# A change to a kernel

A Trainium2 kernel in raw Bass. Each change is traced through the code before it is run; then its result is given, and at the end why.

## The inputs

From the reference program:

~~~python
D_MODEL = 1024
BATCH = 1
SEQ = 256
DEPTH = 2
D_FF = 2816
A_HEADS = 8
A_KV_HEADS = 2
A_HEAD_DIM = 64
WINDOW = 128
A_BLOCK = 128
B_HEADS = 4
B_KEY_DIM = 128
B_VAL_DIM = 128
B_CHUNK = 64
C_HEADS = 16
C_Q_RANK = 256
C_KV_RANK = 256
C_NOPE = 64
C_ROPE = 32
C_V = 64
C_QBLOCK = 128
ROPE_THETA = 10000.0
LN_EPS = 1e-5
RMS_EPS = 1e-6
DEEPNORM_ALPHA = (2 * DEPTH) ** 0.25
DEEPNORM_BETA = (8 * DEPTH) ** -0.25
N_EVEN = (DEPTH + 1) // 2
N_ODD = DEPTH // 2
N_SUB = 3
A_Q_W = A_HEADS * A_HEAD_DIM
A_KV_W = A_KV_HEADS * A_HEAD_DIM
B_K_W = B_HEADS * B_KEY_DIM
B_V_W = B_HEADS * B_VAL_DIM
HYB_SPLITS = (A_Q_W, A_KV_W, A_KV_W, B_K_W, B_K_W, B_K_W, B_V_W, B_V_W)
HYB_IN = sum(HYB_SPLITS)
HYB_OUT = A_Q_W + B_V_W
MLA_DOWN = C_Q_RANK + C_KV_RANK + C_ROPE
F32 = jnp.float32
kernel_name = 'hybrid_swa_hgrn2_mla_macaron_deepnorm_adaln'
_drawn_inputs = setup_inputs
def setup_inputs(seed: int = 0) -> dict:
    key = jax.random.key(seed)
    ks = jax.random.split(key, 24)
    nrm = lambda k, shape, s: jax.random.normal(k, shape, F32) * s
    d = D_MODEL
    return {
        'x': nrm(ks[0], (BATCH, SEQ, d), 1.0),
        'c': nrm(ks[1], (BATCH, d), 1.0),
        'positions': jnp.broadcast_to(jnp.arange(SEQ, dtype=jnp.int32), (BATCH, SEQ)),
        'ada_w': nrm(ks[2], (DEPTH, d, N_SUB * 3 * d), 0.1 * d ** -0.5),
        'ada_b': nrm(ks[3], (DEPTH, N_SUB * 3 * d), 0.01),
        'ln_g': 1.0 + nrm(ks[4], (DEPTH, N_SUB, d), 0.01),
        'ln_b': nrm(ks[5], (DEPTH, N_SUB, d), 0.01),
        'ffn_w_gate': nrm(ks[6], (DEPTH, 2, d, D_FF), d ** -0.5),
        'ffn_w_up': nrm(ks[7], (DEPTH, 2, d, D_FF), d ** -0.5),
        'ffn_w_down': nrm(ks[8], (DEPTH, 2, D_FF, d), DEEPNORM_BETA * D_FF ** -0.5),
        'hyb_w_in': nrm(ks[9], (N_EVEN, d, HYB_IN), d ** -0.5),
        'hyb_w_out': nrm(ks[10], (N_EVEN, HYB_OUT, d), DEEPNORM_BETA * HYB_OUT ** -0.5),
        'attn_sink': nrm(ks[11], (N_EVEN, A_HEADS), 0.5),
        'hgrn_lb_logits': nrm(ks[12], (DEPTH + 1, B_K_W), 0.1),
        'hgrn_norm_w': 1.0 + nrm(ks[13], (N_EVEN, B_HEADS, B_VAL_DIM), 0.01),
        'mla_w_down': nrm(ks[14], (N_ODD, d, MLA_DOWN), d ** -0.5),
        'mla_q_norm': 1.0 + nrm(ks[15], (N_ODD, C_Q_RANK), 0.01),
        'mla_kv_norm': 1.0 + nrm(ks[16], (N_ODD, C_KV_RANK), 0.01),
        'mla_w_uq': nrm(ks[17], (N_ODD, C_Q_RANK, C_HEADS * (C_NOPE + C_ROPE)), C_Q_RANK ** -0.5),
        'mla_w_ukv': nrm(ks[18], (N_ODD, C_KV_RANK, C_HEADS * (C_NOPE + C_V)), C_KV_RANK ** -0.5),
        'mla_w_out': nrm(ks[19], (N_ODD, C_HEADS * C_V, d), DEEPNORM_BETA * (C_HEADS * C_V) ** -0.5),
    }
def setup_inputs(seed=0):
    import zlib
    import numpy as np
    out = dict(_drawn_inputs(seed))
    spreads = {}
    factors = {'ada_b': 6.899,
     'attn_sink': 8.0,
     'hgrn_lb_logits': 8.0,
     'hgrn_norm_w': 8.0,
     'mla_q_norm': 8.0,
     'mla_kv_norm': 8.0}
    for name, (base, spread) in spreads.items():
        noise = np.random.default_rng([zlib.crc32(name.encode()), seed]).standard_normal(out[name].shape)
        drawn = base * np.exp(spread * noise) if base else spread * noise
        out[name] = jnp.asarray(drawn.astype(out[name].dtype))
    for name, factor in factors.items():
        out[name] = (out[name] * factor).astype(out[name].dtype)
    return out
~~~

## The kernel

This version passes the check below. Parts that the changes do not touch are left out, as marked.

~~~python
import math
from contextlib import ExitStack
import numpy as np
import concourse.bass as bass
from concourse import mybir
F32 = mybir.dt.float32
F32R = mybir.dt.float32r
I32 = mybir.dt.int32
ALU = mybir.AluOpType
ACT = mybir.ActivationFunctionType
AX = mybir.AxisListType
P = 128
D = 1024
SEQ = 256
DFF = 2816
KD = D // P
NT = SEQ // P
CW = 256
NCH = DFF // CW
DEPTH = 2
N_SUB = 3
ALPHA = (2 * DEPTH) ** 0.25
LN_EPS = 1e-5
RMS_EPS = 1e-6
TWO_PI = (6.28125, 0.001935005187988281, 3.019916033e-07)
RING = 6
RAW = 3
SLOT = 2048
ADA_RING = 4
ADA_W = 1024
PIECES = KD * 3
def build(nc, A, out):
# ... lines 33 to 38 left out
    ALL_SLOTS = base[-1]
    ffn_units = [2 * NCH * sum(k == "ffn" for k, _, _ in subs[:s]) for s in range(len(subs) + 1)]
    with ExitStack() as ctx:
        def sb(name, shape, dt=F32):
            return ctx.enter_context(nc.sbuf_tensor(name, shape, dt))
        def sem(name):
            return ctx.enter_context(nc.semaphore(name))
# ... lines 46 to 54 left out
        arena = sb("arena", [P, 11264])
# ... lines 56 to 80 left out
        tri = arena[:, 4096:4864].rearrange("p (d m n) -> p d m n", d=2, m=3)
        hg_gate = arena[:, 10240:11264].rearrange("p (t n) -> p t n", t=NT)
        k_dup = arena[:, 4864:5376].rearrange("p (t g n) -> p t g n", t=NT, g=2)
        qa = arena[:, 5376:6400].rearrange("p (t n) -> p t n", t=NT)
        win_s = arena[:, 4864:5892].rearrange("p (b a n) -> p b a n", b=2, a=2)
        va = arena[:, 6400:6656].rearrange("p (t n) -> p t n", t=NT)
        kT = arena[:, 6656:7168].rearrange("p (g n) -> p g n", g=2)
        qT = arena[:, 7168:8192].rearrange("p (h n) -> p h n", h=4)
        dist = arena[:, 8192:8704].rearrange("p (t n) -> p t n", t=NT)
        win_pT = arena[:, 8704:9728].rearrange("p (b n) -> p b n", b=2)
        norm_row = arena[:, 9728:10240]
        lb_rows = arena[:, 10240:11264].rearrange("p (v n) -> p v n", v=2)
        lb_logits = arena[:, 6656:8192].rearrange("p (v n) -> p v n", v=3)
        lb_tmp = arena[:, 8704:9216]
        pos_row = arena[:, 9216:9472].bitcast(I32)
        logf = (arena[:, 4864:5376], arena[:, 9728:10240],
                spare_row[:, 0:512], spare_row[:, 512:1024])
        hexp = arena[:, 5376:7424].rearrange("p (m n) -> p m n", m=4)
        hexpT = arena[:, 7424:8960].rearrange("p (m n) -> p m n", m=3)
        hA = arena[:, 8960:9216].rearrange("p (h n) -> p h n", h=4)
        hS = arena[:, 9216:10240].rearrange("p (d n) -> p d n", d=2)
        c_nat = arena[:, 0:1024].rearrange("p (t n) -> p t n", t=NT)
        c_tmp = arena[:, 1024:2048].rearrange("p (t n) -> p t n", t=NT)
        q_nat = arena[:, 2048:2816].rearrange("p (t h n) -> p t h n", t=NT, h=4)
        k_nat = arena[:, 4096:4864].rearrange("p (t h n) -> p t h n", t=NT, h=4)
        v_nat = arena[:, 0:1024].rearrange("p (b t n) -> p b t n", b=2, t=NT)
# ... lines 107 to 127 left out
        banks = [ctx.enter_context(nc.psum_tensor(f"bank{i}", [P, 512], F32)) for i in range(8)]
        Y = [[banks[0], banks[1]], [banks[2], banks[3]]]
        G = [banks[4], banks[5]]
        T = [banks[6], banks[7]]
# ... lines 132 to 162 left out
        n_ready = sem("n_ready")
        n_tr = sem("n_tr")
        hf_act = sem("hf_act")
        hf_dve = sem("hf_dve")
        h_hi_ready = sem("h_hi_ready")
        h_ready = sem("h_ready")
        pool_step = sem("pool_step")
        ln_rows_in = sem("ln_rows_in")
        x_ready = sem("x_ready")
        out_done = sem("out_done")
        mix_in = sem("mix_in")
        lb_exp = sem("lb_exp")
        lb_pre = sem("lb_pre")
        lb_done = sem("lb_done")
        diff_ready = sem("diff_ready")
        dist_abs = sem("dist_abs")
        dist_ready = sem("dist_ready")
        tri_ready = sem("tri_ready")
        proj_done = sem("proj_done")
        proj_read = sem("proj_read")
        qk_tr = sem("qk_tr")
        qk_act = sem("qk_act")
        qk_dve = sem("qk_dve")
        s_done = sem("s_done")
        s_max = sem("s_max")
        s_exp = sem("s_exp")
# ... lines 189 to 240 left out
                    if subs[n][0] == "ffn":
                        break
                    n += 1
                ada_plan[s] = nxt
        def fin_of(s, c0):
            n = c0 // 5 - 1
            return ada_plan[s][n] if 0 <= n < len(ada_plan[s]) else None
        HG = [(512, 256), (0, 512), (1280, 512), (1792, 512), (768, 512), (2304, 512), (2816, 512)]
        HG_SLOT = [0, 1, 3, 5, 7, 9, 11]
        HOUT = 13
        def hybrid_plan():
            yield from (("enter", 0), ("proj", (0, 0)), ("enter", 1), ("proj", (0, 1)), ("proj", (1, 0)),
                        ("lb", 0), ("proj", (1, 1)), ("qk", 0))
            pieces = [(g, t) for g in range(2, 7) for t in range(NT)]
            for n, piece in enumerate(pieces):
                yield "proj", piece
                yield from attention_step(n, 8)
                if n == 4:
                    yield "sig", 0
            yield "owin", 0
            yield "owin", 1
            yield "log", 0
            yield from (("cum", 0), ("prod", 0), ("turn", 0))
            for n in range(4):
                if n < 3:
                    yield from (("cum", n + 1), ("prod", n + 1))
                yield "chain", n
                if n < 3:
                    yield "turn", n + 1
            yield from (("out", (0, 0)), ("out", (1, 0)), ("hnorm", 0), ("hnorm", 1), ("out", (0, 1)),
                        ("out", (1, 1)), ("out", (2, 0)), ("out", (3, 0)), ("out", (2, 1)), ("out", (3, 1)))
        M_SLOT = {"c": 0, "kr": 2, "uq": 3, "ukv": 4}
        MOUT = 11
        A0, P0, O0, R0 = 8, 14, 4, 2
        MLA_SCALE = 96 ** -0.5
# ... lines 276 to 293 left out
        def mla_piece(stage, m):
            g, t = m
            return {"c": 0, "kr": 2, "uq": 4 + 4 * g, "ukv": 6 + 4 * g}[stage] + t
        def mla_bank(stage, t):
            return banks[t + 2 if stage == "kr" else t]
        def mla_split(stage, m):
            if stage == "owin":
                return [16] if m == (0, 0) else []
            if stage == "out":
                return [17] if m == (0, 1) else []
            g, t = m if isinstance(m, tuple) else (0, m)
            return {("cn", 0): [3], ("cn", 1): [4], ("kr", 1): [5], ("cT", 0): [6], ("cT", 1): [7], ("uq", 1): [8 + 2 * g],
                    ("ukv", 1): [9 + 2 * g]}.get((stage, t), [])
        def mla_width(n):
            return 256 if n == 2 else (768, 1024)[(n + 1) % 2] if 3 <= n < MOUT else SLOT
        def slot_size(j):
            for s, (kind, _, _) in enumerate(subs):
                if kind == "mla" and base[s] <= j < base[s + 1]:
                    return mla_width(j - base[s])
            return SLOT
        def attention_step(n, units):
            for stage, m in (("S", n), ("P", n - 1), ("V", n - 2)):
                if 0 <= m < units:
                    yield stage, m
        def dS_index(m, jj):
            return 2 * m + jj if m < 2 else (4 + m - 2 if jj == 0 else None)
        def dS_before(m):
            return (0, 2, 4, 5)[m]
        def S_last(m, jj):
            return {(0, 1): 1, (1, 1): 3, (2, 0): 2, (3, 0): 4}[m, jj]
        HSTEP = [(0, 0), (1, 1), (0, 1), (1, 0)]
        FIRST = 2 * KD
        def first_piece(a):
            v, k = divmod(a, KD)
            return k, slice(v * D, (v + 1) * D), acc[:, v * D:(v + 1) * D] if v < 2 else acc_gate0
        def gate_base(s):
            return (2, 0)[s] if s < 2 else 2 * s
        class Count:
            def __init__(self, eng, s):
                self.eng, self.s, self.n = eng, s, 0
            def __call__(self, ins):
                ins.then_inc(self.s, 1)
                self.n += 1
            def wait(self):
                self.eng.wait_ge(self.s, self.n)
        def entry_banks(s, t):
            return Y[t] if subs[s][0] == "ffn" else (G[t], T[t])
        def turned(k):
            n = k // 4 * 2 + k % 2
            return slice(n * P, (n + 1) * P)
        def ffn_walk(eng, s, body):
            body(0, 0, None)
            for first, loop in ((1, 0), (6, 1)):
                with eng.Fori(0, 2) as i:
                    body(first, i, loop)
                    body(first + 1, i, loop)
                body(first + 4, 0, None)
        block = ctx.enter_context(nc.Block())
        @block.sync
        def _(sp):
            def load(j0, i, parts):
                if not (isinstance(i, int)) or j0 >= RAW:
                    j = j0 - RAW
                    sp.wait_ge(lo_ready[j % RING], j // RING + 1 + i)
                for dst, src in parts(w_raw[:, j0 % RAW, :]):
                    sp.dma_start(dst, src).then_inc(raw_full[j0 % RAW], 16)
            def block(w, rows, cols, width):
                def parts(raw):
                    k = (rows[1] - rows[0]) // P
                    v = raw[:, 0:k * width].rearrange("p (k n) -> p k n", k=k)
                    for h in range(2):
                        yield (v[:, h * k // 2:(h + 1) * k // 2, :],
                               w[rows[0] + h * k // 2 * P:rows[0] + (h + 1) * k // 2 * P, cols:cols + width]
                               .rearrange("(k p) n -> p k n", p=P))
                return parts
            def ffn_slot(l, half, kind, c):
                def parts(raw):
                    if kind < 2:
                        v = raw.rearrange("p (k n) -> p k n", k=4)
                        for n, w in enumerate((A["ffn_w_gate"], A["ffn_w_up"])):
                            yield (v[:, :, n * CW:(n + 1) * CW],
                                   w[l, half, kind * 512:kind * 512 + 512, bass.ds(c * CW, CW)]
                                   .rearrange("(k p) n -> p k n", p=P))
                    else:
                        for q in range(2):
                            yield (raw[:, q * D:(q + 1) * D],
                                   A["ffn_w_down"][l, half, bass.ds(c * CW + q * P, P), :])
# ... lines 381 to 387 left out
            for s, (kind, l, half) in enumerate(subs):
                if kind == "ffn":
                    def body(c0, i, loop):
                        for q in range(3):
                            load(base[s] + 3 * c0 + q, i, ffn_slot(l, half, q, c0 + 2 * i))
# ... lines 393 to 408 left out
                if kind == "hyb":
                    win = A["hyb_w_in"][0]
                    def mixer_inputs():
                        sp.wait_ge(x_ready, 2 * s)
                        sp.dma_start(lb_logits, A["hgrn_lb_logits"].rearrange("(o a) n -> o a n", o=1)
                                     .broadcast_to([P, 3, 512])).then_inc(mix_in, 16)
                        sp.dma_start(pos_row, A["positions"].broadcast_to([P, SEQ])).then_inc(mix_in, 16)
                        with nc.allow_non_contiguous_dma(reason="256 words"):
                            sp.dma_start(pos_col[:, :], A["positions"][0].rearrange("(t p) -> p t", p=P))\
                                .then_inc(mix_in, 16)
                        sp.dma_start(sink_cols[:, :], A["attn_sink"].broadcast_to([P, 8])).then_inc(mix_in, 16)
                        sp.dma_start(norm_row, A["hgrn_norm_w"].rearrange("o h n -> o (h n)").broadcast_to([P, 512]))\
                            .then_inc(mix_in, 16)
                    for g, (c0, width) in enumerate(HG):
                        for n in range(width * KD // SLOT):
# ... lines 424 to 434 left out
        def _(pool):
            step = Count(pool, pool_step)
            def ada_piece(s, n0, i):
                l, sub = divmod(s, N_SUB)
                a = s * PIECES + n0
                if a >= ADA_RING:
                    pool.wait_ge(acc_step, a - ADA_RING + 1 + 12 * i)
                k, v = divmod(n0, 3)
                pool.dma_start(ada_raw[:, a % ADA_RING, :],
                               ada[l, :, k + 4 * i, sub * 3 * D + v * D:sub * 3 * D + (v + 1) * D])\
                    .then_inc(ada_full[a % ADA_RING], 16)
            def acc_start(s):
                if s == 1:
                    pool.wait_ge(ada_cols, 1)
                else:
                    pool.wait_ge(ada_gate, gate_base(s))
                nc.gpsimd.memset(acc, 0.0).then_inc(acc_init, 1)
                pool.wait_ge(acc_init, s + 1)
                l, sub = divmod(s, N_SUB)
                pool.dma_start(acc[0:1, :], A["ada_b"][l:l + 1, sub * 3 * D:(sub + 1) * 3 * D])\
                    .then_inc(acc_bias, 16)
            step(nc.gpsimd.memset(ident[:, :], 0.0))
            step.wait()
            nc.gpsimd.affine_select(out=ident[:, :], in_=ident[:, :], compare_op=ALU.not_equal, fill=1.0,
                                    base=0, pattern=[[-1, P]], channel_multiplier=1).then_inc(ident_ready, 1)
# ... lines 460 to 467 left out
            pool.dma_start(x[:, 1, :], A["x"][0, P:2 * P, :]).then_inc(x_in[1], 16)
            pool.wait_ge(h_ready, 4)
            for a in range(FIRST, PIECES):
                pool.wait_ge(acc_step, a - ADA_RING + 1)
                k, cols, _ = first_piece(a)
                pool.dma_start(ada_raw[:, a % ADA_RING, :], ada[0, :, k, cols]).then_inc(ada_full[a % ADA_RING], 16)
            def ln_tail(s):
# ... lines 475 to 482 left out
                for t in range(NT):
# ... lines 484 to 490 left out
                    step(nc.gpsimd.tensor_tensor(x[:, t, :], x[:, t, :], ln_rows[:, 0, :], ALU.mult))
                    step.wait()
                    nc.gpsimd.tensor_tensor(x[:, t, :], x[:, t, :], ln_rows[:, 1, :], ALU.add).then_inc(x_ready, 1)
                pool.wait_ge(x_ready, 2 * (s + 1))
            for s, (kind, _, _) in enumerate(subs):
                if kind == "ffn":
                    for loop, nxt in enumerate(ada_plan[s]):
                        acc_start(nxt)
                        if loop == 0:
                            pool.wait_ge(h_ready, 4 * s + 4)
                        with pool.Fori(0, 2) as i:
                            for n in range(12):
                                ada_piece(nxt, n, i)
                if kind == "hyb":
                    pool.wait_ge(y_ready, 2 * s)
                    F, B = tri[:, 0, 0, :], tri[:, 1, 0, :]
                    step(nc.gpsimd.memset(tri[:, :, 0, :], 1.0))
                    step(nc.gpsimd.memset(half_sel[:, :], 0.0))
                    step.wait()
                    step(nc.gpsimd.affine_select(out=F, in_=F, compare_op=ALU.is_ge, fill=0.0, base=0,
                                                 pattern=[[1, P]], channel_multiplier=-1))
                    step(nc.gpsimd.affine_select(out=B, in_=B, compare_op=ALU.is_ge, fill=0.0, base=0,
                                                 pattern=[[-1, P]], channel_multiplier=1))
                    step.wait()
                    step(nc.gpsimd.memset(F[0:64, 64:128], 0.0))
                    step(nc.gpsimd.memset(B[64:128, 0:64], 0.0))
                    step(nc.gpsimd.memset(half_sel[0:64, 0:1], 1.0))
                    step(nc.gpsimd.memset(half_sel[64:128, 1:2], 1.0))
                    step.wait()
                    step(nc.gpsimd.tensor_copy(tri[:, 0, 1, :], F))
                    step(nc.gpsimd.tensor_copy(tri[:, 1, 1, :], B))
                    step(nc.gpsimd.tensor_tensor(tri[:, 0, 2, :], B, ident[:, :], ALU.subtract))
                    step(nc.gpsimd.tensor_tensor(tri[:, 1, 2, :], F, ident[:, :], ALU.subtract))
                    step.wait()
                    for j in range(2):
                        for d in range(2):
                            blk = tri[64 * j + 32 * d:64 * j + 32 * d + 32, d, 1, 64 * j:64 * j + 64]
                            step(nc.gpsimd.tensor_scalar(blk, blk, -1.0, None, ALU.add))
                    step.wait()
                    pool.sem_inc(tri_ready, 1)
                    pool.wait_ge(mix_in, 80)
                    for t in range(NT):
                        nc.gpsimd.tensor_tensor(dist[:, t, :].bitcast(I32), pos_row,
                                                pos_col[:, t:t + 1].broadcast_to([P, SEQ]), ALU.subtract)\
                            .then_inc(diff_ready, 1)
                    pool.wait_ge(dist_abs, 1)
                    for t in range(NT):
                        nc.gpsimd.affine_select(out=dist[:, t, :], in_=dist[:, t, :], compare_op=ALU.is_ge,
                                                fill=1e30, base=P if t == 0 else 0,
                                                pattern=[[-1 if t == 0 else 1, SEQ]],
                                                channel_multiplier=1 if t == 0 else -1).then_inc(dist_ready, 1)
                    pool.wait_ge(lb_done, 1)
                    for stage, m in hybrid_plan():
                        if stage == "sig":
                            pool.wait_ge(sig_ready, 1)
                            for d, t in HSTEP:
                                step(nc.gpsimd.tensor_tensor(hf[:, d, t, :], hf[:, d, t, :], lb_rows[:, 1, :], ALU.mult))
                                step.wait()
                                nc.gpsimd.tensor_tensor(hf[:, d, t, :], hf[:, d, t, :], lb_rows[:, 0, :], ALU.add)\
                                    .then_inc(f_ready, 1)
                        elif stage == "proj" and m[0] == 6:
                            pool.wait_ge(proj_read, 2 * m[0] + m[1] + 1)
                            nc.gpsimd.tensor_tensor(hg_gate[:, m[1], :], hg_gate[:, m[1], :], norm_row, ALU.mult)\
                                .then_inc(gate_mul, 1)
# ... lines 555 to 578 left out
                if kind == "mla":
# ... lines 580 to 583 left out
                    def rotate(x, t, done, outs):
                        h = x.shape[1]
                        cos, sin = (rot[:, v, t:t + 1, :].broadcast_to([P, h, 16]) for v in range(2))
                        a, b = x[:, :, 0:16], x[:, :, 16:32]
                        for n, (u, v) in enumerate(((a, cos), (b, sin), (a, sin), (b, cos))):
                            step(nc.gpsimd.tensor_tensor(rp[:, n, 0:h, :], u, v, ALU.mult))
                        step.wait()
                        for out in outs:
                            nc.gpsimd.tensor_tensor(out[:, :, 0:16], rp[:, 0, 0:h, :], rp[:, 1, 0:h, :], ALU.subtract)
                            op = nc.gpsimd.tensor_tensor(out[:, :, 16:32], rp[:, 2, 0:h, :], rp[:, 3, 0:h, :], ALU.add)
                        op.then_inc(done, 1)
# ... lines 595 to 619 left out
        def _(act):
            def split_hi(j0, i):
                if isinstance(i, int) and j0 >= ALL_SLOTS:
                    return
                act.wait_ge(raw_full[j0 % RAW], 32 * (j0 // RAW + 1 + RING // RAW * i))
                if j0 >= RING:
                    act.wait_ge(slot_used, j0 - RING + 1 + RING * i)
                n = slot_size(j0)
                nc.scalar.activation(w_hi[:, j0 % RING, 0:n], w_raw[:, j0 % RAW, 0:n], ACT.Copy).then_inc(hi_ready, 1)
            def enter(s, t, between=None):
                u = 2 * s + t
                act.wait_ge(n_tr, 2 * u + 1)
                if t == 0:
                    act.wait_ge(mods_ready, s + 1)
                if u > 0:
                    act.wait_ge(h_ready, 2 * u)
                for half in range(2):
                    for k in (4 * half, 4 * half + 1):
                        c = turned(k)
                        mm = nc.scalar.activation(scratch[:, k * P:(k + 1) * P], entry_banks(s, t)[0][:, c], ACT.Identity,
                                                  bias=mod_B[:, s, k:k + 1], scale=mod_G[:, s, k:k + 1])
                    mm.then_inc(hf_act, 1)
                    act.wait_ge(hf_act, 2 * u + half + 1)
                    act.wait_ge(hf_dve, 2 * u + half + 1)
                    nc.scalar.activation(hT_hi[:, 4 * half:4 * half + 4, t * P:(t + 1) * P],
                                         scratch[:, half * 512:half * 512 + 512].rearrange("p (k n) -> p k n", k=4),
                                         ACT.Copy).then_inc(h_hi_ready, 1)
                    if half == 0 and between is not None:
                        between()
            def attention_exp(m):
                act.wait_ge(s_max, m + 1)
                if m >= 4:
                    act.wait_ge(o_att, m - 3)
                for a in range(2):
                    op = nc.scalar.activation(win_s[:, m % 2, a, :], win_s[:, m % 2, a, :], ACT.Exp,
                                              bias=neg_max[:, m % 2, a:a + 1], accum_out=den[:, m % 4, a:a + 1])
                op.then_inc(s_exp, 1)
            def gate_half(s, half, bank):
                w = 0.5 if subs[s][0] == "ffn" else 1.0
                act.wait_ge(ada_gate, gate_base(s) + 2 - half)
                nc.scalar.activation(gate_row[:, s % 3, half * 512:half * 512 + 512], bank[:, :], ACT.Copy,
                                     bias=w, scale=w).then_inc(gate_ready, 1)
# ... lines 662 to 667 left out
            for s, (kind, _, _) in enumerate(subs):
                if kind == "ffn":
                    def silu(t, u):
                        act.wait_ge(gu_done, u + 1)
                        nc.scalar.activation(sg[:, t, :], G[t][:, 0:CW], ACT.Silu).then_inc(silu_done, 1)
                    def take_hi(t, u):
                        act.wait_ge(hid_tr, u + 1)
                        nc.scalar.activation(fT_hi[:, t, :], T[t][:, 0:CW], ACT.Copy).then_inc(fT_hi_ready, 1)
# ... lines 676 to 766 left out
                            if m == (0, 0):
                                act.wait_ge(proj_done, P0 + 20)
                            act.wait_ge(o_tr, O0 + 2 * half + t + 1)
                            nc.scalar.activation(hT_hi[:, 4 * half:4 * half + 4, t * P:(t + 1) * P],
                                                 banks[6 + t][:, :].rearrange("p (k n) -> p k n", k=4), ACT.Copy)\
                                .then_inc(o_hi, 1)
                        for n in mla_split(stage, m):
                            split_hi(base[s] + n, 0)
                if kind == "hyb":
                    for stage, m in hybrid_plan():
                        if stage == "enter":
                            enter(s, m)
                        elif stage == "lb":
                            act.wait_ge(diff_ready, 2)
                            nc.scalar.activation(dist[:, :, :], dist[:, :, :].bitcast(I32), ACT.Abs).then_inc(dist_abs, 1)
                            act.wait_ge(lb_pre, 1)
                            nc.scalar.activation(lb_logits, lb_logits, ACT.Exp).then_inc(lb_exp, 1)
                        elif stage == "proj":
                            g, t = m
                            act.wait_ge(proj_done, 2 * g + t + 1)
                            b = Y[0][t]
                            if g == 0:
                                kk = b[:, 0:128].rearrange("p (g n) -> p g n", g=2)
                                for c in range(2):
                                    nc.scalar.activation(k_dup[:, t, :, c * 64:c * 64 + 64], kk, ACT.Copy)
                                op = nc.scalar.activation(va[:, t, :], b[:, 128:256], ACT.Copy)
                            elif g == 1:
                                op = nc.scalar.activation(qa[:, t, :], b[:, :], ACT.Copy, scale=0.125)
                            elif g in (2, 3):
                                op = nc.scalar.activation(hf[:, g - 2, t, :], b[:, :], ACT.Copy)
                            elif g == 4:
                                op = nc.scalar.activation(hq[:, t, :], b[:, :], ACT.Copy)
                            elif g == 5:
                                op = nc.scalar.activation(hv[:, t, :], b[:, :], ACT.Copy)
                            else:
                                if t == 0:
                                    act.wait_ge(f_ready, 4)
                                op = nc.scalar.activation(hg_gate[:, t, :], b[:, :], ACT.Silu)
                            op.then_inc(proj_read, 1)
                            if g == 6 and t == 0:
                                act.wait_ge(proj_read, 10)
                                nc.scalar.activation(hq[:, :, :], hq[:, :, :], ACT.Silu).then_inc(hq_ready, 1)
                            if 2 * g + t >= 1:
                                split_hi(base[s] + 2 * g + t + 2, 0)
                        elif stage == "sig":
                            act.wait_ge(proj_read, 8)
                            nc.scalar.activation(hf[:, :, :, :], hf[:, :, :, :], ACT.Sigmoid).then_inc(sig_ready, 1)
                        elif stage == "qk":
                            act.wait_ge(lb_done, 1)
                            for n in range(2):
                                act.wait_ge(qk_tr, n + 1)
                                nc.scalar.activation(qT[:, 2 * n:2 * n + 2, :], G[n][:, :], ACT.Copy).then_inc(qk_act, 1)
                        elif stage == "S":
                            attention_exp(m)
                        elif stage == "P":
                            act.wait_ge(p_tr, m + 1)
                            if m >= 2:
                                act.wait_ge(pv_done, m - 1)
                            nc.scalar.activation(win_pT[:, m % 2, :], banks[6][:, :], ACT.Copy).then_inc(pT_ready, 1)
                        elif stage == "owin":
                            act.wait_ge(o_tr, m + 1)
# ... lines 828 to 867 left out
        def _(dve):
            step = Count(dve, dve_step)
            def split_lo(j0, i):
                if isinstance(i, int) and j0 >= ALL_SLOTS:
                    return
                dve.wait_ge(hi_ready, j0 + 1 + RING * i)
                n = slot_size(j0)
                nc.vector.tensor_tensor(w_lo[:, j0 % RING, 0:n], w_raw[:, j0 % RAW, 0:n],
                                        w_hi[:, j0 % RING, 0:n].bitcast(F32), ALU.subtract)\
                    .then_inc(lo_ready[j0 % RING], 1)
            def ada_piece(s, n0, i):
                a = s * PIECES + n0
                k, v = divmod(n0, 3)
                dve.wait_ge(ada_full[a % ADA_RING], 16 * ((a - FIRST) // ADA_RING + 1 + 3 * i))
                if n0 == 0:
                    dve.wait_ge(acc_bias, 16 * s)
                if a > 2:
                    dve.wait_ge(acc_step, a - 2 + 12 * i)
                nc.vector.scalar_tensor_tensor(out=acc[:, v * D:(v + 1) * D], in0=ada_raw[:, a % ADA_RING, :],
                                               scalar=cond[:, 1, bass.ds(k + 4 * i, 1)], in1=acc[:, v * D:(v + 1) * D],
                                               op0=ALU.mult, op1=ALU.add).then_inc(acc_step, 1)
            def enter(s, t, between=None):
                u = 2 * s + t
                dve.wait_ge(n_tr, 2 * u + 2)
                if u > 0:
                    dve.wait_ge(h_ready, 2 * u)
                if t == 0:
                    dve.wait_ge(mods_ready, s + 1)
                for half in range(2):
                    for k in (4 * half + 2, 4 * half + 3):
                        op = nc.vector.tensor_scalar(scratch[:, k * P:(k + 1) * P], entry_banks(s, t)[1][:, turned(k)],
                                                     mod_G[:, s, k:k + 1], mod_B[:, s, k:k + 1], ALU.mult, ALU.add)
                    op.then_inc(hf_dve, 1)
                if between is not None:
                    between()
                for half in range(2):
                    dve.wait_ge(h_hi_ready, 2 * u + half + 1)
                    ks = slice(4 * half, 4 * half + 4)
                    nc.vector.tensor_tensor(hT_lo[:, ks, t * P:(t + 1) * P],
                                            scratch[:, half * 512:half * 512 + 512].rearrange("p (k n) -> p k n", k=4),
                                            hT_hi[:, ks, t * P:(t + 1) * P].bitcast(F32), ALU.subtract)\
                        .then_inc(h_ready, 1)
            def mods(s, bank):
                dve.wait_ge(ada_cols, s + 1)
# ... lines 912 to 917 left out
                step(nc.vector.tensor_scalar(mod_1s[:, :], bank[:, 8:16], 1.0, None, ALU.add))
                step.wait()
                g, b = ln_col[:, (s - 1) * 8:s * 8], ln_col[:, 48 + (s - 1) * 8:48 + s * 8]
                nc.vector.tensor_tensor(mod_G[:, s, :], mod_1s[:, :], g, ALU.mult)
                step(nc.vector.tensor_tensor(mod_B[:, s, :], mod_1s[:, :], b, ALU.mult))
                step.wait()
                nc.vector.tensor_tensor(mod_B[:, s, :], mod_B[:, s, :], bank[:, 0:8], ALU.add).then_inc(mods_ready, 1)
            def residual(s, t):
                u = 2 * s + t
                dve.wait_ge(y_ready, u + 1)
                if t == 0:
                    dve.wait_ge(gate_ready, max(gate_base(s) + 2, 4))
                if s > 0:
                    dve.wait_ge(x_ready, 2 * (s - 1) + t + 1)
                dve.wait_ge(h_ready, 2 * (2 * s + 2 + (t == 1 and s < last_sub)))
                for half in range(2):
                    c = slice(half * 512, half * 512 + 512)
# ... lines 935 to 940 left out
            def norm(s, t):
                u = 2 * s + t
                for half in range(2):
                    c = slice(half * 512, half * 512 + 512)
                    dve.wait_ge(dve_step, step.n - 1)
                    step(nc.vector.bn_stats(stats[:, half, :], x[:, t, c]))
                step.wait()
                step(nc.vector.bn_aggr(mean_var[:, :], stats[:, :, :]))
                step.wait()
                nc.vector.tensor_scalar(var_eps[:, :], mean_var[:, 1:2], LN_EPS, None, ALU.add).then_inc(var_ready, 1)
                dve.wait_ge(rstd_ready, u + 1)
                nc.vector.tensor_scalar(x[:, t, :], x[:, t, :], mean_var[:, 0:1], rstd[:, 0:1],
                                        ALU.subtract, ALU.mult).then_inc(n_ready, 1)
            def hybrid(s):
                for stage, m in hybrid_plan():
                    if stage == "enter":
                        if m == 1:
                            enter(s, 1)
                    elif stage == "lb":
                        dve.wait_ge(mix_in, 80)
                        step(nc.vector.tensor_tensor(lb_tmp, lb_logits[:, 0, :], lb_logits[:, 1, :], ALU.max))
                        step.wait()
                        step(nc.vector.tensor_tensor(lb_tmp, lb_tmp, lb_logits[:, 2, :], ALU.max))
                        step.wait()
                        for v in range(3):
                            op = nc.vector.tensor_tensor(lb_logits[:, v, :], lb_logits[:, v, :], lb_tmp, ALU.subtract)
                        op.then_inc(lb_pre, 1)
                        dve.wait_ge(lb_exp, 1)
                        step(nc.vector.tensor_tensor(lb_tmp, lb_logits[:, 0, :], lb_logits[:, 1, :], ALU.add))
                        step.wait()
                        step(nc.vector.tensor_tensor(lb_tmp, lb_tmp, lb_logits[:, 2, :], ALU.add))
                        step.wait()
                        step(nc.vector.reciprocal(lb_tmp, lb_tmp))
                        step.wait()
                        step(nc.vector.tensor_tensor(lb_rows[:, 0, :], lb_logits[:, 0, :], lb_tmp, ALU.mult))
                        step.wait()
                        nc.vector.tensor_scalar(lb_rows[:, 1, :], lb_rows[:, 0, :], -1.0, 1.0, ALU.mult, ALU.add)\
                            .then_inc(lb_done, 1)
                    elif stage == "proj":
                        if 2 * m[0] + m[1] >= 1:
                            split_lo(base[s] + 2 * m[0] + m[1] + 2, 0)
                    elif stage == "qk":
                        dve.wait_ge(qk_tr, 3)
                        nc.vector.tensor_copy(kT[:, :, :], banks[6][:, :].rearrange("p (g n) -> p g n", g=2))\
                            .then_inc(qk_dve, 1)
                        dve.wait_ge(dist_ready, 2)
                    elif stage == "S":
                        t, p = divmod(m, 4)
                        b = m % 2
                        dve.wait_ge(s_done, m + 1)
# ... lines 991 to 1000 left out
                        step(nc.vector.tensor_copy(win_s[:, b, :, SEQ], sink_cols[:, 2 * p:2 * p + 2]))
                        step.wait()
                        nc.vector.tensor_reduce(neg_max[:, b, :], win_s[:, b, :, :], AX.X, ALU.max, negate=True)\
                            .then_inc(s_max, 1)
                    elif stage == "V":
# ... lines 1006 to 1011 left out
                        dve.wait_ge(pv_done, m + 1)
                        step.wait()
                        for a in range(2):
                            h = 2 * p + a
# ... lines 1016 to 1068 left out
                    elif stage == "hnorm":
                        dve.wait_ge(sq_ready, m + 1)
                        step(nc.vector.tensor_reduce(ssq[:, 4 * m:4 * m + 4],
                                                     hexp[:, m, :].rearrange("p (h n) -> p h n", h=4), AX.X, ALU.add))
                        step.wait()
                        nc.vector.tensor_scalar(ssq[:, 4 * m:4 * m + 4], ssq[:, 4 * m:4 * m + 4], 1.0 / P, RMS_EPS,
                                                ALU.mult, ALU.add).then_inc(ms_ready, 1)
                        dve.wait_ge(rms_ready, m + 1)
                        dve.wait_ge(gate_mul, m + 1)
# ... lines 1078 to 1086 left out
            def mla(s):
                for stage, m in mla_plan():
                    if stage == "enter":
                        if m == 1:
# ... lines 1091 to 1093 left out
                            for t in range(NT):
                                step(nc.vector.tensor_copy(turns[:, 0, t, 0:1], pos_col[:, t:t + 1]))
                            step.wait()
                            for t in range(NT):
                                for v in range(2):
                                    op = nc.vector.tensor_scalar(angle[:, v, t, :], freq[:, :], turns[:, 0, t, 0:1], None, ALU.mult)
                            step(op)
                            step.wait()
                            for v in range(2):
                                op = nc.vector.tensor_scalar(turns[:, v, :, :], angle[:, v, :, :], 0.5 / math.pi, (0.25, 0.0)[v],
                                                             ALU.mult, ALU.add)
                            step(op)
                            step.wait()
                            step(nc.vector.tensor_scalar(turns[:, :, :, :], turns[:, :, :, :], 12582912.0, -12582912.0,
                                                         ALU.add, ALU.add))
                            step.wait()
                            for part in TWO_PI:
                                step(nc.vector.scalar_tensor_tensor(out=angle[:, :, :, :], in0=turns[:, :, :, :], scalar=-part,
# ... lines 1112 to 1171 left out
            def out_lo(n, k0, bank, t):
                dve.wait_ge(o_hi, n + 1)
                hi = hT_hi[:, k0:k0 + 4, t * P:(t + 1) * P]
                nc.vector.tensor_tensor(hT_lo[:, k0:k0 + 4, t * P:(t + 1) * P],
                                        bank[:, :].rearrange("p (k n) -> p k n", k=4), hi.bitcast(F32),
                                        ALU.subtract).then_inc(o_ready, 1)
# ... lines 1178 to 1207 left out
                    def hidden(t, u):
                        dve.wait_ge(silu_done, u + 1)
                        nc.vector.tensor_tensor(hid[:, t, :], sg[:, t, :], G[t][:, CW:2 * CW], ALU.mult)\
                            .then_inc(hid_ready, 1)
                    def take_lo(t, u):
                        dve.wait_ge(fT_hi_ready, u + 1)
                        nc.vector.tensor_tensor(fT_lo[:, t, :], T[t][:, 0:CW], fT_hi[:, t, :].bitcast(F32),
                                                ALU.subtract).then_inc(fT_ready, 1)
# ... lines 1216 to 1259 left out
            def ada_cols_of(s, bank):
                for v in range(2):
                    pe.wait_ge(acc_step, (s + 1) * PIECES if s > 0 else (v + 1) * KD)
                    for k in range(KD):
                        mm = nc.tensor.matmul(bank[:, v * KD + k:v * KD + k + 1],
                                              acc[:, v * D + k * P:v * D + (k + 1) * P], ones[:, 0:1],
                                              start=True, stop=True)
                mm.then_inc(ada_cols, 1)
            def ada_gate_of(s, half, bank):
                part = (acc_gate0 if s == 0 else acc[:, 2 * D:3 * D])[:, half * 512:half * 512 + 512]
                mm = nc.tensor.matmul(bank[:, :], ones[:, :], part,
                                      start=True, stop=True)
                mm.then_inc(ada_gate, 1)
            def enter(s, t):
                if s > 0:
                    pe.wait_ge(n_ready, 2 * (s - 1) + t + 1)
                for bank, ks in zip(entry_banks(s, t), ((0, 1, 4, 5), (2, 3, 6, 7))):
                    for k in ks:
                        mm = nc.tensor.transpose(bank[:, turned(k)], x[:, t, k * P:(k + 1) * P], ident[:, :])
                    mm.then_inc(n_tr, 1)
            def product(dst, a_hi, a_lo, b_hi, b_lo, start, stop, before=None):
                mm = nc.tensor.matmul(dst, a_hi, b_hi, start=start, stop=False)
                if before is not None:
                    mm.then_inc(before, 1)
                nc.tensor.matmul(dst, a_lo, b_hi, start=False, stop=False)
                return nc.tensor.matmul(dst, a_hi, b_lo, start=False, stop=stop)
            def slot_wait(j0, i):
                pe.wait_ge(lo_ready[j0 % RING], j0 // RING + 1 + i)
# ... lines 1288 to 1593 left out
                    def turn(t, c0, i, frees_slot=False):
                        pe.wait_ge(hid_ready, ffn_units[s] + 2 * c0 + 4 * i + t + 1)
                        for q in range(2):
                            mm = nc.tensor.transpose(T[t][:, q * P:(q + 1) * P], hid[:, t, q * P:(q + 1) * P],
                                                     ident[:, :])
                            if q == 0 and frees_slot:
                                mm.then_inc(slot_used, 1)
                        mm.then_inc(hid_tr, 1)
# ... lines 1602 to 1672 left out
_INS = ["x", "c", "positions", "ada_w", "ada_b", "ln_g", "ln_b", "ffn_w_gate", "ffn_w_up", "ffn_w_down",
        "hyb_w_in", "hyb_w_out", "attn_sink", "hgrn_lb_logits", "hgrn_norm_w", "mla_w_down", "mla_q_norm",
        "mla_kv_norm", "mla_w_uq", "mla_w_ukv", "mla_w_out"]
def kernel(**inputs):
# ... lines 1677 to 1682 left out
    for name in _INS:
        a = _np.ascontiguousarray(inputs[name])
        arrays[f"in_{name}_dram"] = a
        aps[name] = nc.dram_tensor(f"in_{name}_dram", a.shape, _mybir.dt.from_np(a.dtype), kind="ExternalInput").ap()
    out = nc.dram_tensor("out_0_dram", (1, SEQ, D), F32, kind="ExternalOutput").ap()
# ... lines 1688 to 1691 left out
~~~

## The check

Each version is built for the chip and then run in the instruction-level simulator with its race detector on. The run must end, and the outputs must be finite and agree with the reference within bounds. A version can fail by a data race, a semaphore race, a deadlock, NaN or inf, wrong values, a read of memory that it has not written, or a refusal by the build. The simulator fills memory that was never written with NaN and refuses most reads of bytes that still belong to an earlier tile.

## Change 1, to the kernel above

~~~diff
--- before.py
+++ after.py
@@ -90,8 +90,8 @@
         win_pT = arena[:, 8704:9728].rearrange("p (b n) -> p b n", b=2)
         norm_row = arena[:, 9728:10240]
         lb_rows = arena[:, 10240:11264].rearrange("p (v n) -> p v n", v=2)
-        lb_logits = arena[:, 6656:8192].rearrange("p (v n) -> p v n", v=3)
-        lb_tmp = arena[:, 8704:9216]
+        lb_logits = arena[:, 1536:3072].rearrange("p (v n) -> p v n", v=3)
+        lb_tmp = arena[:, 3072:3584]
         pos_row = arena[:, 9216:9472].bitcast(I32)
         logf = (arena[:, 4864:5376], arena[:, 9728:10240],
                 spare_row[:, 0:512], spare_row[:, 512:1024])
@@ -173,7 +173,9 @@
         mix_in = sem("mix_in")
         lb_exp = sem("lb_exp")
         lb_pre = sem("lb_pre")
-        lb_done = sem("lb_done")
+        lb_sum = sem("lb_sum")
+        lb_rows_ready = sem("lb_rows_ready")
+        lb_rec = sem("lb_rec")
         diff_ready = sem("diff_ready")
         dist_abs = sem("dist_abs")
         dist_ready = sem("dist_ready")
@@ -250,13 +252,12 @@
         HOUT = 13
         def hybrid_plan():
             yield from (("enter", 0), ("proj", (0, 0)), ("enter", 1), ("proj", (0, 1)), ("proj", (1, 0)),
-                        ("lb", 0), ("proj", (1, 1)), ("qk", 0))
+                        ("dist", 0), ("proj", (1, 1)), ("qk", 0))
             pieces = [(g, t) for g in range(2, 7) for t in range(NT)]
             for n, piece in enumerate(pieces):
                 yield "proj", piece
                 yield from attention_step(n, 8)
-                if n == 4:
-                    yield "sig", 0
+                yield from {0: (("lb", 0),), 1: (("lb", 1),), 4: (("sig", 0),)}.get(n, ())
             yield "owin", 0
             yield "owin", 1
             yield "log", 0
@@ -539,7 +540,24 @@
                                                 fill=1e30, base=P if t == 0 else 0,
                                                 pattern=[[-1 if t == 0 else 1, SEQ]],
                                                 channel_multiplier=1 if t == 0 else -1).then_inc(dist_ready, 1)
-                    pool.wait_ge(lb_done, 1)
+                    pool.wait_ge(h_ready, 4 * s + 4)
+                    step(nc.gpsimd.tensor_tensor(lb_tmp, lb_logits[:, 0, :], lb_logits[:, 1, :], ALU.max))
+                    step.wait()
+                    step(nc.gpsimd.tensor_tensor(lb_tmp, lb_tmp, lb_logits[:, 2, :], ALU.max))
+                    step.wait()
+                    for v in range(3):
+                        op = nc.gpsimd.tensor_tensor(lb_logits[:, v, :], lb_logits[:, v, :], lb_tmp, ALU.subtract)
+                    op.then_inc(lb_pre, 1)
+                    pool.wait_ge(lb_exp, 1)
+                    step(nc.gpsimd.tensor_tensor(lb_tmp, lb_logits[:, 0, :], lb_logits[:, 1, :], ALU.add))
+                    step.wait()
+                    nc.gpsimd.tensor_tensor(lb_tmp, lb_tmp, lb_logits[:, 2, :], ALU.add).then_inc(lb_sum, 1)
+                    pool.wait_ge(lb_rec, 1)
+                    step(nc.gpsimd.tensor_tensor(lb_rows[:, 0, :], lb_logits[:, 0, :], lb_tmp, ALU.mult))
+                    step.wait()
+                    nc.gpsimd.tensor_scalar(lb_rows[:, 1, :], lb_rows[:, 0, :], -1.0, 1.0, ALU.mult, ALU.add)\
+                        .then_inc(lb_rows_ready, 1)
+                    pool.wait_ge(lb_rows_ready, 1)
                     for stage, m in hybrid_plan():
                         if stage == "sig":
                             pool.wait_ge(sig_ready, 1)
@@ -776,9 +794,10 @@
                     for stage, m in hybrid_plan():
                         if stage == "enter":
                             enter(s, m)
-                        elif stage == "lb":
+                        elif stage == "dist":
                             act.wait_ge(diff_ready, 2)
                             nc.scalar.activation(dist[:, :, :], dist[:, :, :].bitcast(I32), ACT.Abs).then_inc(dist_abs, 1)
+                        elif stage == "lb" and m == 0:
                             act.wait_ge(lb_pre, 1)
                             nc.scalar.activation(lb_logits, lb_logits, ACT.Exp).then_inc(lb_exp, 1)
                         elif stage == "proj":
@@ -793,6 +812,8 @@
                             elif g == 1:
                                 op = nc.scalar.activation(qa[:, t, :], b[:, :], ACT.Copy, scale=0.125)
                             elif g in (2, 3):
+                                if (g, t) == (3, 1):
+                                    act.wait_ge(lb_rows_ready, 1)
                                 op = nc.scalar.activation(hf[:, g - 2, t, :], b[:, :], ACT.Copy)
                             elif g == 4:
                                 op = nc.scalar.activation(hq[:, t, :], b[:, :], ACT.Copy)
@@ -812,7 +833,6 @@
                             act.wait_ge(proj_read, 8)
                             nc.scalar.activation(hf[:, :, :, :], hf[:, :, :, :], ACT.Sigmoid).then_inc(sig_ready, 1)
                         elif stage == "qk":
-                            act.wait_ge(lb_done, 1)
                             for n in range(2):
                                 act.wait_ge(qk_tr, n + 1)
                                 nc.scalar.activation(qT[:, 2 * n:2 * n + 2, :], G[n][:, :], ACT.Copy).then_inc(qk_act, 1)
@@ -957,25 +977,9 @@
                         if m == 1:
                             enter(s, 1)
                     elif stage == "lb":
-                        dve.wait_ge(mix_in, 80)
-                        step(nc.vector.tensor_tensor(lb_tmp, lb_logits[:, 0, :], lb_logits[:, 1, :], ALU.max))
-                        step.wait()
-                        step(nc.vector.tensor_tensor(lb_tmp, lb_tmp, lb_logits[:, 2, :], ALU.max))
-                        step.wait()
-                        for v in range(3):
-                            op = nc.vector.tensor_tensor(lb_logits[:, v, :], lb_logits[:, v, :], lb_tmp, ALU.subtract)
-                        op.then_inc(lb_pre, 1)
-                        dve.wait_ge(lb_exp, 1)
-                        step(nc.vector.tensor_tensor(lb_tmp, lb_logits[:, 0, :], lb_logits[:, 1, :], ALU.add))
-                        step.wait()
-                        step(nc.vector.tensor_tensor(lb_tmp, lb_tmp, lb_logits[:, 2, :], ALU.add))
-                        step.wait()
-                        step(nc.vector.reciprocal(lb_tmp, lb_tmp))
-                        step.wait()
-                        step(nc.vector.tensor_tensor(lb_rows[:, 0, :], lb_logits[:, 0, :], lb_tmp, ALU.mult))
-                        step.wait()
-                        nc.vector.tensor_scalar(lb_rows[:, 1, :], lb_rows[:, 0, :], -1.0, 1.0, ALU.mult, ALU.add)\
-                            .then_inc(lb_done, 1)
+                        if m == 1:
+                            dve.wait_ge(lb_sum, 1)
+                            nc.vector.reciprocal(lb_tmp, lb_tmp).then_inc(lb_rec, 1)
                     elif stage == "proj":
                         if 2 * m[0] + m[1] >= 1:
                             split_lo(base[s] + 2 * m[0] + m[1] + 2, 0)
~~~

### Trace

1. The hunks in order.
 - `lb_logits` moves from arena words 6656:8192 to 1536:3072, and `lb_tmp` from 8704:9216 to 3072:3584.
 - Semaphore `lb_done` goes; `lb_sum`, `lb_rows_ready` and `lb_rec` come, a net gain of two.
 - In `hybrid_plan`, the early `("lb", 0)` becomes `("dist", 0)`. `("lb", 0)` follows piece 0, `("lb", 1)` follows piece 1, and `("sig", 0)` still follows piece 4.
 - Pool loses its `lb_done` wait. It gains a wait on `h_ready` and the max, subtract, sum and row arithmetic.
 - ACT's `lb` stage is split into `dist` and `lb` 0. Piece (3, 1) waits for `lb_rows_ready`, and the `qk` stage loses its `lb_done` wait.
 - DVE keeps only `reciprocal`, at `lb` 1, and loses its `mix_in` wait.

2. Plan order. The pieces are (2,0), (2,1), (3,0), (3,1), (4,0) and onward. Piece n=0 is followed by S(0) and then lb 0. Piece n=1 is followed by S(1), P(0) and then lb 1. n=2 is followed by S(2), P(1), V(0), and n=3 is piece (3,1). The dict's `get(n, ())` yields nothing at other trips, and n=4 still yields `sig`.

3. Does the new address collide with hybrid data? `hf`, `hq` and `hv` are declared in lines that are left out. From use, `hf[:, d, t, :]` is 4 × 512 = 2048 words, and `hq` and `hv` are 1024 words each. If they fill 0:4096 below `tri` at 4096, `hf[:, 1, 1, :]` is 1536:2048, `hq` 2048:3072 and `hv` 3072:4096. The logits would then cover `hf[1,1]` and all of `hq`, and `lb_tmp` the first half of `hv`. The printed guard `if (g, t) == (3, 1): act.wait_ge(lb_rows_ready, 1)` stands at exactly the first ACT write into that range. (2,0), (2,1) and (3,0) would write 0:1536. Pieces g=4 and g=5 follow on ACT after the wait. The layout itself remains unseen.

4. Does `lb_rows_ready` cover every reader of the logits and temporary? Its increment is on the last Pool instruction, the `lb_rows[:, 1, :]` scalar op. That is issued after `step.wait()` on the multiply that reads `lb_logits[:, 0, :]` and `lb_tmp`. The exp on ACT and the reciprocal on DVE were awaited earlier through `lb_exp` and `lb_rec`. All accesses are finished before (3,1) is copied.

5. Pool's chain hop by hop. First max: its inputs are DMA data, covered by `pool.wait_ge(mix_in, 80)`, five loads of 16. The second max follows `step.wait()`, as do the subtracts. The three subtracts do not depend on each other and only the last increments `lb_pre`. Is one increment enough? The Trainium skill's GPSIMD engine page says each core starts instruction N+1 when it finishes its share of N, and completion needs all eight cores. The third subtract's completion therefore implies the first two. The lanes touch their own partitions.

6. ACT waits for `lb_pre` 1, exponentiates in place, and raises `lb_exp`. Pool waits for it, then overwrites `lb_tmp`; the subtracts that read it are ordered through `lb_pre`. The second add follows `step.wait()` and raises `lb_sum`. DVE waits for `lb_sum` 1, takes the reciprocal in place and raises `lb_rec`, for which Pool waits before the multiply. Each of these semaphores has one increment and is waited on at 1, so no other increment can satisfy the wait. `step` counts only stepped instructions, so the unstepped ones leave its arithmetic intact.

7. DVE lost `mix_in`, yet stage S reads `sink_cols`, a mixer DMA. Is that read still ordered? DVE at `qk` does `dve.wait_ge(dist_ready, 2)`. Pool raises `dist_ready` only after `pool.wait_ge(mix_in, 80)`, and `qk` precedes every S. The order survives through Pool.

8. ACT lost `lb_done` before writing `qT` at 7168:8192. That wait kept `qT` off the old logits at 6656:8192, and `kT` at 6656:7168 overlapped them too. The logits no longer live there. ACT has entered both tiles by then, behind `n_tr`, which PE raises after `n_ready` of the preceding sub-block. `win_pT` at 8704:9728 overlaps `pos_row` at 9216:9472; ACT's `diff_ready` 2 wait in `dist` orders Pool's last read of `pos_row` before the P copy.

9. Deadlock question. Pool's `h_ready` wait of 4s+4 = 8 for s=1 needs DVE's `enter(s, 1)`, which comes before `qk`. Pool has already issued the `dist_ready` increments that DVE needs at `qk`, and those need ACT's `dist`, which needs only `diff_ready`. At lb 0 ACT blocks on `lb_pre`, which needs nothing beyond `h_ready` and earlier Pool work. At lb 1 DVE blocks on `lb_sum`, which needs ACT's lb 0, reached after `s_max` 1 from DVE's S(0). ACT at (3,1) needs `lb_rec`, reached by DVE after S(1). S(1) needs PE's scores and DVE's `split_lo` of the earlier slots, fed by ACT's `split_hi` at pieces 0 and 1. All of those come before (3,1), so no printed edge points backward. PE's attention code is left out, so its waits are not counted here.

10. Moved writes of `lb_rows` at 10240:11264 and `lb_tmp` at 3072:3584, now on Pool. Could `scratch` be alive there? Its address is left out. All reads of `scratch` by this entry end at `h_ready` 4s+4, the value Pool waits for first, so either location is safe from it. `hg_gate` reuses 10240:11264 behind `f_ready` 4, after Pool's last use of the rows.

11. The DMA into 1536:3072 is released only by `x_ready` 2s, not by the end of this sub-block's entry. Could `scratch`, `acc` or `ada_raw` still be in use there? Their declarations are left out. The earlier sub-block's ada reads are scheduled by `fin_of` at c0=5 and c0=10, inside the ffn walk, so `acc` should be spent. If `scratch` lay in 1536:3072 the entry would overwrite the logits, and Pool's wait would not help. No printed line shows that it does; this stays open as an address risk, not a finding.

12. Operand legality. Pool takes fp32 SBUF `tensor_tensor` with max, subtract, add and mult, and a two-op `tensor_scalar` with immediates. No PSUM operand appears. The reciprocal is on VectorE in SBUF. The sizes are unchanged and no SBUF is added. The values are the same formula: max-shifted exp, sum, reciprocal, then 1 − row.

13. `lb_done` in unseen code would fail at build by name. Every printed use is removed: DVE's increment and the waits on ACT and Pool. The `dist` tag and `lb` 1 match no printed branch on engines that ignore them, as `lb` matched none on Pool before.

14. Weighing. No printed line yields a race, cycle or wrong value. The riskiest new access is the early DMA of logits into 1536:3072, shared with later `hf` and `hq` data; the ACT wait on `lb_rows_ready` at (3,1) closes its later end, and `x_ready` 2s guards its start. If it does fail, a clobbered or racing arena range is likeliest. The forecast is a pass.

Verdict before the run: it passes the check (chance of passing: 79 in 100).

### Result

The version was refused by the build.

~~~text
AssertionError: tensor_tensor on nc.gpsimd: max with in0 dt.float32, in1 dt.float32 and out dt.float32 has no Pool-engine datapath: with a floating-point out the Pool engine runs only pow, or add, subtract and mult on floating-point inputs (neuron-cc: NCC_IBIR766 "the Pool engine only supports pow/add/subtract/mult for float TensorTensor", or NCC_IXCG966 / NCC_IXCG083 when in0 is a 32- or 64-bit integer); use nc.vector.tensor_tensor
  line 1692, in kernel: build(nc, aps, out)
  line 435, in build: @block.gpsimd
  line 544, in _: step(nc.gpsimd.tensor_tensor(lb_tmp, lb_logits[:, 0, :], lb_logits[:, 1, :], ALU.max))
~~~

## Trying a fix

The build refuses line 544: `tensor_tensor` on `nc.gpsimd` with `ALU.max`, float32 inputs and output. By the message, Pool has only pow, add, subtract and mult there. Change 1 moved the max-shifted softmax from DVE to Pool, including two max instructions; the second, on `lb_logits[:, 2, :]`, would be refused likewise. The other printed Pool float `tensor_tensor` calls use mult, add or subtract. A repair can supply the maximum from an engine that has it, finished before Pool subtracts. DVE's `lb` 0, after S(0), serves: Pool and ACT then wait for work DVE reaches before its next `split_lo`. DVE must wait for `h_ready` before writing `lb_tmp`. `lb_rec` can signal twice: 1 for the maximum, 2 for the reciprocal.

~~~diff
--- before.py
+++ after.py
@@ -542,8 +542,5 @@
                                                 channel_multiplier=1 if t == 0 else -1).then_inc(dist_ready, 1)
                     pool.wait_ge(h_ready, 4 * s + 4)
-                    step(nc.gpsimd.tensor_tensor(lb_tmp, lb_logits[:, 0, :], lb_logits[:, 1, :], ALU.max))
-                    step.wait()
-                    step(nc.gpsimd.tensor_tensor(lb_tmp, lb_tmp, lb_logits[:, 2, :], ALU.max))
-                    step.wait()
+                    pool.wait_ge(lb_rec, 1)
                     for v in range(3):
                         op = nc.gpsimd.tensor_tensor(lb_logits[:, v, :], lb_logits[:, v, :], lb_tmp, ALU.subtract)
@@ -553,5 +550,5 @@
                     step.wait()
                     nc.gpsimd.tensor_tensor(lb_tmp, lb_tmp, lb_logits[:, 2, :], ALU.add).then_inc(lb_sum, 1)
-                    pool.wait_ge(lb_rec, 1)
+                    pool.wait_ge(lb_rec, 2)
                     step(nc.gpsimd.tensor_tensor(lb_rows[:, 0, :], lb_logits[:, 0, :], lb_tmp, ALU.mult))
                     step.wait()
@@ -978,4 +975,10 @@
                             enter(s, 1)
                     elif stage == "lb":
+                        if m == 0:
+                            dve.wait_ge(mix_in, 80)
+                            dve.wait_ge(h_ready, 4 * s + 4)
+                            step(nc.vector.tensor_tensor(lb_tmp, lb_logits[:, 0, :], lb_logits[:, 1, :], ALU.max))
+                            step.wait()
+                            nc.vector.tensor_tensor(lb_tmp, lb_tmp, lb_logits[:, 2, :], ALU.max).then_inc(lb_rec, 1)
                         if m == 1:
                             dve.wait_ge(lb_sum, 1)
~~~

No float max remains on Pool. The second DVE max raises `lb_rec` to 1 before the subtracts; the reciprocal raises it to 2 only after `lb_sum`, hence after Pool's first wait. ACT's `lb` 0 now waits on DVE's `lb` 0, which needs S(0) but no later ACT stage, so no printed cycle appears. No semaphore or space is added. The unseen layout around 1536:3584 remains the chief risk, since the refusal hid any arena race. Chance of passing: 77 in 100.

The patched version passed the check.

The run of the patched version showed no further refusal, race or deadlock; it was not run on a chip. The patch cures the fault, giving up Pool for both maxima. "Moved the max-shifted softmax" is too wide: exp was and stays on ACT, the reciprocal on DVE. DVE's `mix_in` wait repeats order from `dist_ready`. "DVE must wait for `h_ready`" guesses at `scratch`'s left-out address, and no run tested that wait alone. DVE's `qk`, after `dist_ready`, is another place, untried.

## Why change 1 failed

The deciding rule comes from the build's message: each ALU operation of a float `tensor_tensor` has to be one that Pool runs, whatever the ordering. Before the change both maxima stood on `nc.vector`, and that protected them. The Trainium skill's GPSIMD page advises VectorE over GPSIMD for elementwise add/mul/max, as a choice between engines, which can read as though max were available on both; the message disagrees for floats.

On a chip. The build refuses this version, so no program exists and nothing reaches a chip.

The trace in hindsight. Step 12 went wrong: "Pool takes fp32 SBUF `tensor_tensor` with max, subtract, add and mult". It checked dtype, memory and the absence of PSUM, but listed max with the other three operations without checking it. Step 5 followed the two max lines only for ordering. Step 14 forecast a pass on the strength of step 12, and its guess that a clobbered or racing arena range would be the likeliest failure was wrong too: the fault was a refusal of the operation.

The printed code gave a warning. The float `nc.gpsimd.tensor_tensor` calls printed before the change are the `ln_tail` scaling, the `tri` masks, the `hf` update, `hg_gate` and `rotate`, and none takes a maximum. The only maxima printed there are on `nc.vector`: the two in the old `lb` branch, and `tensor_reduce` in stage S. In the printed code the operation was therefore new to Pool and needed its own check. The code alone does not state the rule, but no printed line of the passing kernel supported the claim.

The ordering steps were never reached by the refused build. The patched version keeps the new addresses, the `lb_rows_ready` guard, Pool's `h_ready` wait and its chain from the subtracts on, and it passed. The address risk that step 11 left open did not show as a fault in that run.

To carry over. When a change moves elementwise work from VectorE to Pool, check each ALU operation with its dtypes against what Pool accepts. By this message a float `tensor_tensor` there may be pow, add, subtract or mult, but not max.
